# A change to a kernel

A Trainium2 kernel in raw Bass. Each change is traced through the code before it is run; then its result is given, and at the end why.

## The inputs

From the reference program:

~~~python
D_MODEL = 1024
BATCH = 1
SEQ = 256
DEPTH = 2
POOL_WINDOWS = (2, 4, 8, 16)
POOL_GROUP = 128
POOL_WIDTH = POOL_GROUP * len(POOL_WINDOWS)
ATTN_HEADS = 8
HEAD_DIM = 64
ATTN_WIDTH = ATTN_HEADS * HEAD_DIM
MOBA_BLOCK = 256
MOBA_TOPK = 3
Q_CHUNK = 64
RNN_BLOCKS = 10
RNN_BLOCK = 128
RNN_WIDTH = RNN_BLOCKS * RNN_BLOCK
RNN_CONV = 4
RG_C = 8.0
D_FF = 2816
FFN_CONV = 3
EPS = 1e-6
NEG_INF = -1e30
N_EVEN = (DEPTH + 1) // 2
N_ODD = DEPTH // 2
DEPTH_2 = 1
N_BRANCH = 4
D_MIX = D_MODEL // N_BRANCH
HEAD_A = 64
H_A = D_MIX // HEAD_A
LORA_W = 32
LORA_A = 32
LORA_V = 32
LORA_G = 64
LNX_EPS = 64e-5
CHUNK = 128
GROUP_B = 64
G_B = D_MIX // GROUP_B
CONV_K = 3
GROUP_D = 16
G_D = D_MIX // GROUP_D
N_STATE = 64
D_FF_2 = 4 * D_MODEL
LN_EPS = 1e-5
A_COLS = 3 * D_MIX + LORA_W + LORA_A + LORA_G
B_COLS = 2 * D_MIX
C_COLS = 3 * D_MIX
D_COLS = D_MIX
GATE_COLS = N_BRANCH * D_MODEL
OFF_B = A_COLS
OFF_C = OFF_B + B_COLS
OFF_D = OFF_C + C_COLS
OFF_G = OFF_D + D_COLS
def setup_inputs(seed=0):
    out = dict(first_inputs(seed))
    for name, value in second_inputs(seed + 1).items():
        if name != "x":
            out[name + "_2"] = value
    return out
def setup_inputs(seed=0):
    import zlib
    import numpy as np
    out = dict(_drawn_inputs(seed))
    spreads = {}
    factors = {'pa_q_gain': 5.107,
     'pa_k_gain': 5.546,
     'rg_conv_b': 2.992,
     'rg_b_a': 64.0,
     'rg_b_x': 47.717,
     'ffn_conv_b': 5.204,
     'rwkv_w2_2': 8.0,
     'rwkv_a0_2': 8.0,
     'rwkv_a2_2': 4.32,
     'rwkv_kk_2': 26.56,
     'rwkv_ka_2': 6.289,
     'rwkv_rk_2': 3.112,
     'rwkv_lnx_w_2': 8.0,
     'rwkv_lnx_b_2': 64.0,
     'sg_ln_w_2': 8.0,
     'sg_ln_b_2': 64.0,
     'sg_bs_2': 7.443,
     's5_a_re_2': 64.0,
     's5_a_im_2': 64.0,
     's5_b_re_2': 64.0,
     's5_b_im_2': 64.0,
     's5_c_re_2': 64.0,
     's5_c_im_2': 64.0,
     's5_log_dt_2': 64.0}
    for name, (base, spread) in spreads.items():
        noise = np.random.default_rng([zlib.crc32(name.encode()), seed]).standard_normal(out[name].shape)
        drawn = base * np.exp(spread * noise) if base else spread * noise
        out[name] = __import__('jax').numpy.asarray(drawn.astype(out[name].dtype))
    for name, factor in factors.items():
        out[name] = (out[name] * factor).astype(out[name].dtype)
    return out
~~~

## The kernel

This version passes the check below. Parts that the changes do not touch are left out, as marked.

~~~python
from contextlib import ExitStack
import concourse.bass as bass
import numpy as np
from concourse import mybir
F32 = mybir.dt.float32
F32R = mybir.dt.float32r
ALU = mybir.AluOpType
ACT = mybir.ActivationFunctionType
AX = mybir.AxisListType.X
MUL, ADD, SUB, MAX, MIN = ALU.mult, ALU.add, ALU.subtract, ALU.max, ALU.min
T = 256
TWO_PI = 6.283185307179586
# ... lines 13 to 21 left out
VOFF, NVEC = {}, 0
# ... lines 23 to 35 left out
def const_arrays():
# ... lines 37 to 44 left out
    hi = np.where(k <= q + 128, k - (q + 128), -1e34)
    c["dm"] = np.concatenate([lo, hi], 1)
    n = np.arange(1, 257)
    c["invc"] = np.tile(np.concatenate([1.0 / np.minimum(n, w) for w in (2, 4, 8, 16)]), (128, 1))
# ... lines 49 to 61 left out
    st = np.zeros((128, 4, 8))
# ... lines 63 to 65 left out
    return [np.concatenate([np.asarray(c[n], np.float32) for n, _ in names], 1) for names in (CONSTS, CONSTS2)]
def split8(nk):
# ... lines 68 to 86 stand in the diff
        for m in ms:
            k = 0
            for n in split8(nk):
                o.append((w, m, k, n))
                k += n
    ada = iter(range(24))
# ... lines 93 to 103 stand in the diff
        if m == 1:
# ... lines 105 to 119 left out
    for at in PLAN:
# ... lines 121 to 139 left out
NR, NS, AHEAD = 6, 5, 3
# ... lines 141 to 144 left out
        self.sem, self.n, self.at = sem, 0, {}
    def up(self, key, by=1):
        self.n += by
        self.at[key] = self.n
        return self.sem, by
    def alias(self, key):
        self.at[key] = self.n
    def wait_ge(self, e, key=None):
        if not Signal.dry:
            v, k = self.n if key is None else self.at[key], (id(e), id(self))
            if Signal.passed.get(k, 0) < v:
                Signal.passed[k] = v
                e.wait_ge(self.sem, v)
class Blank:
    def then_inc(self, *_):
        return self
# ... lines 161 to 164 left out
def build(nc, d, out):
    with ExitStack() as ctx:
        cnt = [0]
        def alloc(stack, name, shape, dt=F32):
            cnt[0] += 1
            return stack.enter_context(nc.sbuf_tensor(f"{name}_{cnt[0]}", shape, dt))
        def signal(name):
            return Signal(ctx.enter_context(nc.semaphore("s_" + name)))
        ps = [ctx.enter_context(nc.psum_tensor(f"ps{i}", [128, 512], F32)) for i in range(8)]
        cst = alloc(ctx, "cst", [128, NCONST])
        vec = alloc(ctx, "vec", [128, NVEC])
        x = alloc(ctx, "x", [128, 8, T])
        hh = alloc(ctx, "hh", [128, 8, T + 2], F32R)
        hl = alloc(ctx, "hl", [128, 8, T + 2], F32R)
# ... lines 179 to 183 left out
        rst = alloc(ctx, "rst", [128, T])
        sqa = alloc(ctx, "sqa", [128, T])
        sqt = alloc(ctx, "sqt", [128, 3, T])
        shw = alloc(ctx, "shw", [128, 3])
        dmy = alloc(ctx, "dmy", [128, 1])
        cosT = alloc(ctx, "cosT", [128, 8, T])
        sinT = alloc(ctx, "sinT", [128, 8, T])
# ... lines 191 to 194 left out
        sc32 = alloc(ctx, "sc32", [128, 8, 32])
        mrow = alloc(ctx, "mrow", [128, 512])
        st = ExitStack()
# ... lines 198 to 207 stand in the diff
        tb = alloc(st, "tb", [128, 16 + T])
# ... lines 209 to 217 stand in the diff
        hidl = [alloc(st, "hidl", [128, 22, T], F32R)] * 2
# ... lines 219 to 224 left out
        st = ExitStack()
# ... lines 226 to 235 left out
        st = ExitStack()
# ... lines 237 to 244 left out
        st = ExitStack()
# ... lines 246 to 254 left out
        N, NR_, MK = (alloc(s2, n, [128, 2, 4, 128]) for n in ("N", "NR", "MK"))
# ... lines 256 to 274 left out
        st = ExitStack()
# ... lines 276 to 287 left out
        X, Y, Q, NL = v4(bks), v4(ve), v4(kr), v4(al_)
        S0 = [ve[:, i, :].rearrange("p (j i) -> p j i", j=2) for i in range(4)]
# ... lines 290 to 295 stand in the diff
            n = dict(CONSTS)[name]
            return cst[:, COFF[name] + lo:COFF[name] + (n if hi is None else hi)]
        def P(name, i=0, n=1):
            return vec[:, VOFF[name] + i:VOFF[name] + i + n]
        def bc(name):
            return C(name).unsqueeze(1).to_broadcast([128, 4, 128])
        ones, blk, ident = C("ones"), C("blk"), C("ident")
        cpar = [s5p[:, n, :] for n in range(20)]
# ... lines 304 to 317 left out
        def tail(w, m, nk=8):
            return chunks(w, m, nk)[-1][0]
        gslot, turns, before, held = {}, 0, {}, [None] * 3
        for m, n in (at for at in PLAN if isinstance(at, tuple)):
            if n:
# ... lines 323 to 325 left out
                before[m, n] = held[i], held[j]
# ... lines 327 to 334 stand in the diff
        square, sum_v, sum_g, stat = signal("square"), signal("sum_dve"), signal("sum_pool"), signal("stat")
        mean, root, scaled, hhigh, hlow = (signal(n) for n in ("mean", "root", "scaled", "hhigh", "hlow"))
# ... lines 337 to 343 stand in the diff
        sv_act, sv_dve = signal("sconv_act"), signal("sconv_dve")
        sg_pe, sg_act, sg_dve = signal("sg_pe"), signal("sg_act"), signal("sg_dve")
        s5_pe, s5_act, s5_dve, s5_pool = signal("s5_pe"), signal("s5_act"), signal("s5_dve"), signal("s5_pool")
        rw_pe, rw_act, rw_dve = signal("rwkv_pe"), signal("rwkv_act"), signal("rwkv_dve")
        fin = signal("final")
        where = {}
# ... lines 350 to 353 left out
        def width(n):
# ... lines 355 to 360 stand in the diff
            freed = {}
            held = set()
            spin = [0]
            def mm(o, l, r, start=True, stop=True):
                return e.matmul(o, l, r, start=start, stop=stop)
            def take(key):
# ... lines 367 to 376 left out
            def give(key, s, ev):
                b = where[key]
                held.discard(b)
                freed[b] = s, ev
# ... lines 381 to 395 left out
            def project(w, ms, n):
                linear(w, ms, lambda k: (hh[:, k, 0:T], hl[:, k, 0:T]), 8, lambda k: hlow.wait_ge(e, (n, "scaled", k)))
# ... lines 398 to 415 left out
            def stats(n):
                p = take(("stat", n))
                (sum_g if n else sum_v).wait_ge(e, (n, 6))
                mm(p[:, 0:T], ones, sqa[:, :], True, False)
                square.wait_ge(e, (n, 7))
                mm(p[:, 0:T], ones, sqt[:, 2, :], False).then_inc(*stat.up(n))
                give(("stat", n), mean, n)
            def residual(n, w, nk, of, need, also=None):
                for ms in ([0, 1], [2], [3], [4], [5], [6], [7]) if nk == 8 else [[m] for m in range(8)]:
                    linear(w, ms, of, nk, need)
                    for m in ms:
                        give((w, m), resid, (n, m))
                        if also:
                            also(m)
# ... lines 430 to 448 left out
            def mod_turn():
                r, ada["late"] = ada["late"], None
                if r is not None:
                    p = take(("mod", r))
                    ada_act.wait_ge(e, r)
                    for q in range(4):
                        t = e.transpose(p[:, q * 128:q * 128 + 128], mrow[:, q * 128:q * 128 + 128], ident)
# ... lines 456 to 477 stand in the diff
                        at_act.wait_ge(e, ("v", 3))
                        for j in range(4):
# ... lines 480 to 540 stand in the diff
                early(n)
                for i, at in enumerate(EARLY[n]):
                    give(at, ff_dve, (l, "lift", i))
# ... lines 544 to 554 left out
                def also(m):
# ... lines 556 to 866 left out
        def scalar_program(e):
            split = [0]
            ada = [0]
            def act(o, i, func, scale=1.0, bias=0.0, acc=None):
                return e.activation(o, i, func, bias=bias, scale=scale, accum_out=acc)
# ... lines 872 to 881 left out
            def out_of(w, m, nk=8):
                through.wait_ge(e, tail(w, m, nk))
                return ps[where[w, m]][:, 0:T]
            def gather(n, m):
# ... lines 886 to 892 left out
                elif n:
                    stat.wait_ge(e, n - 1)
                act(sqt[:, 2 if m == 7 else m % 2, :], x[:, m, :], ACT.Square).then_inc(*square.up((n, m)))
                if m == 5 and n:
                    act(dmy[:, :], C("ones", 0, 1), ACT.Sqrt)
            def stats(n):
# ... lines 899 to 905 stand in the diff
                        ada_dve.wait_ge(e, "gsc")
                        sh = mod[:, 24 * (n - 4):24 * (n - 4) + 8].unsqueeze(2).to_broadcast([128, 8, 2])
                        act(hh[:, :, T:T + 2], sh, ACT.Copy).then_inc(*hhigh.up((n, "shift")))
                act(hh[:, m, 0:T], x[:, m, :], ACT.Copy, gain(n, m)).then_inc(*hhigh.up((n, m)))
            def h_tiles(n):
# ... lines 911 to 947 left out
            def s5_params():
# ... lines 949 to 963 left out
                for n in range(8):
# ... lines 965 to 967 left out
                    act(sinT[:, n, :], a, ACT.Sin, 6.283185).then_inc(*par_act.up(("sin", n)))
                    act(cosT[:, n, :], z, ACT.Sin, 6.283185).then_inc(*par_act.up(("cos", n)))
                    yield
            steps = s5_params()
            def pool_attn():
# ... lines 973 to 1044 stand in the diff
                        mod_step()
                residual(1, "pa_w_out", 8, also)
# ... lines 1047 to 1290 left out
            def relu_ffn():
# ... lines 1292 to 1296 left out
                for m in range(32):
# ... lines 1298 to 1302 left out
                    else:
                        if m > 3:
                            ff_dve.wait_ge(e, (2, "lo", m - 4))
                        act(r, out_of("ffn_w1", m), ACT.Relu).then_inc(*ff_act.up((2, "relu", m)))
                    ff_act.wait_ge(e, (2, "relu", m))
                    act(r, r, ACT.Square).then_inc(*ff_act.up((2, "sq", m)))
                    if m:
# ... lines 1310 to 1328 stand in the diff
            conv_ffn(1)
# ... lines 1330 to 1334 left out
        def vector_program(e):
            split = [0]
            ada = {"n": 0, "late": None}
            def tt(o, a, b, op):
                return e.tensor_tensor(o, a, b, op)
            def ts(o, a, s1, s2, op0, op1=None):
                return e.tensor_scalar(o, a, s1, None, op0) if s2 is None else e.tensor_scalar(o, a, s1, s2, op0, op1)
            def stt(o, a, s, b, op0, op1):
                return e.scalar_tensor_tensor(out=o, in0=a, scalar=s, in1=b, op0=op0, op1=op1)
            def low_of(lo, src, hi):
                return tt(lo, src, hi.bitcast(F32), SUB)
            def feed(c):
                while split[0] < min(c + AHEAD + 1, len(order)):
                    n = split[0]
                    split[0] += 1
                    if n in turn:
                        nk, j = order[n][3], turn[n] % NS
                        high.wait_ge(e, n)
                        low_of(wlo[j][:, 0:nk, :], ring[n % NR][:, 0:nk, :], whi[j][:, 0:nk, :]).then_inc(*low.up(n))
            def out_of(w, m, nk=8):
                through.wait_ge(e, tail(w, m, nk))
                return ps[where[w, m]][:, 0:T]
            def stats(n):
                stat.wait_ge(e, n)
                ts(rst[:, :], ps[where["stat", n]][:, 0:T], 1.0 / 1024, 1e-6, MUL, ADD).then_inc(*mean.up(n))
                root.wait_ge(e, n)
                e.reciprocal(rst[:, :], rst[:, :]).then_inc(*mean.up(("rst", n)))
# ... lines 1362 to 1386 left out
            def lift(o, n, i):
                w, m = EARLY[n][i]
                p = out_of(w, m)
                if n > 3:
                    e.tensor_copy(shw[:, i:i + 1], ps[where[w, m]][:, T:T + 1]).then_inc(*shifted.up((n, i)))
                return tt(o, p, rst[:, :], MUL)
# ... lines 1393 to 1414 left out
            def mod_step():
                n = ada["n"]
                ada["n"] += 1
                feed(number["ada_w", n, 1])
                if n % 8 == 7:
                    ada["late"] = n // 8
# ... lines 1421 to 1433 left out
            def s5_params():
# ... lines 1435 to 1495 left out
                for n in range(8):
# ... lines 1497 to 1508 left out
                    ts(z, a, 0.25, None, ADD).then_inc(*par_dve.up(("z", n)))
                    round_off(z, tmp).then_inc(*par_dve.up(("cos", n)))
                    yield
# ... lines 1512 to 1592 stand in the diff
                    if m == 0:
                        mod_step()
# ... lines 1595 to 2012 left out
            def relu_ffn():
# ... lines 2014 to 2017 left out
                def low_of_hid(m):
                    ff_act.wait_ge(e, (2, "hi", m))
                    low_of(hid2l[:, m, :], zz[:, m % 4, :], hid2h[:, m, :]).then_inc(*ff_dve.up((2, "lo", m)))
                for m in range(32):
                    feed(tail("ffn_w1", m))
                    if m:
# ... lines 2024 to 2042 stand in the diff
            conv_ffn(1)
            for _ in steps:
# ... lines 2045 to 2049 left out
            for k in range(8):
                stt(x[:, k, :], x[:, k, :], P("final_g", k), rst[:, :], MUL, MUL).then_inc(*fin.up(k))
        def gpsimd_program(e):
            def add_squares(n):
                for m in range(1, 7):
# ... lines 2055 to 2060 stand in the diff
                rg_act.wait_ge(e, ("i", m))
                e.tensor_tensor(ii[:, m, :], ii[:, m, :], xr[:, m, :], MUL).then_inc(*rg_pool.up(("ix", m)))
            add_squares(3)
            add_squares(4)
# ... lines 2065 to 2073 stand in the diff
                    if n - NR in turn:
                        low.wait_ge(e, n - NR)
                    else:
                        through.wait_ge(e, n - NR)
                if w == "rg_w_out":
                    src, dst = d[w][k], ring[i][:, :, :].rearrange("p a b -> p (a b)")
                elif w == "ada_w":
                    r, c = (m % 8) * 128, (m // 8) * 2048 + k * 1024
                    src, dst = d[w][r:r + 128, c:c + 1024], ring[i][:, :, :].rearrange("p a b -> p (a b)")
                else:
                    src, dst = d[w][m, :, k:k + nk, :], ring[i][:, 0:nk, :]
                e.dma_start(dst, src).then_inc(*landed[i].up(n, 16))
            for m in range(8):
                fin.wait_ge(e, m)
                e.dma_start(out[:, m, :], x[:, m, :]).then_inc(*x_out.up("all", 16))
# ... lines 2089 to 2095 stand in the diff
            program(Blank())
        Signal.dry, Signal.passed = False, {}
# ... lines 2098 to 2139 left out
    o["pa_w_in"] = tiles(a["pa_w_in"][0])
    o["pool_w"] = a["pa_pool_w"][0].transpose(1, 0, 2)
    o["pa_w_out"] = tiles(a["pa_w_out"][0])
    o["rg_w_in"] = tiles(a["rg_w_in"][0])
# ... lines 2144 to 2149 left out
    o["w_in"] = tiles(a["w_in_2"][0])
# ... lines 2151 to 2175 left out
~~~

## The check

Each version is built for the chip and then run in the instruction-level simulator with its race detector on. The run must end, and the outputs must be finite and agree with the reference within bounds. A version can fail by a data race, a semaphore race, a deadlock, NaN or inf, wrong values, a read of memory that it has not written, or a refusal by the build. The simulator fills memory that was never written with NaN and refuses most reads of bytes that still belong to an earlier tile.

## Change 1, to the kernel above

~~~diff
--- before.py
+++ after.py
@@ -68,19 +68,23 @@
     n = -(-nk // 8)
     return [nk // n + (i < nk % n) for i in range(n)]
 ADA_IN = ((), (2, 5, 8, 11, 14, 17, 19, 21))
-ADA_PA = (3, 4, 5, 6, 7, 8, 9)
 ADA_RG = ((5, 7, 9), (1, 3, 5, 7, 8))
 YW = ((0, 2), (2, 2), (4, 2), (6, 4))
 EARLY = [
-    [("pa_w_in", 4), ("pa_w_in", 5), ("pa_w_in", 6)],
+    [("pa_w_in", 4)],
     [("ffn_w_in0", 0), ("ffn_w_in0", 22), ("ffn_w_in0", 1)],
     [("rg_w_in", 10), ("rg_w_in", 11), ("rg_w_in", 12)],
     [("ffn_w_in1", 0), ("ffn_w_in1", 22), ("ffn_w_in1", 1)],
     [("w_in", 6), ("w_in", 2), ("w_in", 3)],
     [("ffn_w1", 0), ("ffn_w1", 1), ("ffn_w1", 2)],
 ]
-HEAD_NORMS = {8: (), 9: (), 10: (0, 1), 11: (2, 3), 12: (4,), 13: (5,), 14: (6,), 15: (7,)}
 RI = ((), (), (), (), (), (), (0, 1), (2, 3), (4, 5), (6,), (7,), (8,), (9,)) + ((),) * 7
+ATTN = [
+    4, 8, 5, 9, 6, ("N", 0), 10, ("B", 0), 7, ("S", 0), 11, ("S", 1), ("P", 0), 12, ("N", 1), ("S", 2), ("P", 1), ("T", 0),
+    13, ("B", 1), ("S", 3), ("P", 2), ("T", 1), ("A",), 14, ("S", 4), ("P", 3), ("T", 2), 15, ("S", 5), ("P", 4), ("T", 3), ("A",),
+    3, ("V",), ("S", 6), ("P", 5), ("T", 4), 2, ("O", 0), ("S", 7), ("P", 6), ("T", 5), ("A",), 1, ("O", 1), ("P", 7), ("T", 6),
+    ("A",), 0, ("T", 7), ("O", 2), ("G", 3), ("A",), ("G", 2), ("A",), ("O", 3), ("G", 1), ("A",), ("G", 0),
+]
 def weight_order():
     o = []
     def whole(w, nk, ms):
@@ -93,11 +97,10 @@
     def columns():
         n = next(ada)
         o.extend(("ada_w", n, z, 0) for z in range(2))
-    whole("pa_w_in", 8, range(4, 16))
-    for i in range(11):
-        if 1 <= i < 5:
-            whole("pa_w_in", 8, (i - 1,))
-        if i in ADA_PA:
+    for at in ATTN:
+        if isinstance(at, int):
+            whole("pa_w_in", 8, (at,))
+        elif at[0] == "A":
             columns()
     for m in range(8):
         whole("pa_w_out", 8, (m,))
@@ -198,10 +201,8 @@
         u = alloc(st, "u", [128, 4, 16 + T])
         qk = alloc(st, "qk", [128, 8, T])
         sq = alloc(st, "sq", [128, 4, T])
-        rq = alloc(st, "rq", [128, 2, T])
         vf = alloc(st, "vf", [128, 4, T])
         vt = alloc(st, "vt", [128, 2, 512])
-        pa = alloc(st, "pa", [128, 8, T])
         pah = alloc(st, "pah", [128, 8, T], F32R)
         pal = alloc(st, "pal", [128, 8, T], F32R)
         ta = alloc(st, "ta", [128, 16 + T])
@@ -209,9 +210,12 @@
         pw = alloc(st, "pw", [128, 4, 128])
         gq = alloc(st, "gq", [128, 1])
         cst2 = alloc(st, "cst2", [128, 1408])
-        L = alloc(st, "L", [128, 3, 384])
-        PT = alloc(st, "PT", [128, 3, 384])
-        sm = alloc(st, "sm", [128, 3, 8])
+        L = alloc(st, "L", [128, 8, 384])
+        PT = alloc(st, "PT", [128, 8, 384])
+        sm = alloc(st, "sm", [128, 8, 8])
+        tk = alloc(st, "tk", [128, 3, 4])
+        iv = alloc(st, "iv", [128, 2, 16])
+        ivk = alloc(st, "ivk", [128, 2, 2, 128])
         st.close()
         st = ExitStack()
         hidh = [alloc(st, "hidh", [128, 22, T], F32R)] * 2
@@ -290,6 +294,7 @@
         U0, SA, R, BT, o_ = fr, ld, aa, cs, fk
         fg, yb, yc, yd = (yin[:, 2 * n:2 * n + 2, :] for n in range(4))
         ga = cosT
+        dms = [a[:, :, :].rearrange("p a t -> p (a t)")[:, q * 384:q * 384 + 384] for a, q in [(cosT, q) for q in range(5)] + [(sinT, q) for q in range(3)]]
         lifted = {6: At[:, 0, :], 2: At[:, 1, :], 3: Rt[:, 0, :]}
         gt = [sqa[:, :], sqt[:, 2, :], rst[:, :]]
         def C(name, lo=0, hi=None):
@@ -327,8 +332,8 @@
                 held[i] = ("sum", m, n)
                 if n == 3:
                     held[j] = ("both", m)
-        xin = [signal(f"x_in{m}") for m in range(8)]
-        vecs_in, ones_in, consts_in, pool_in = (signal(n) for n in ("vecs_in", "ones_in", "consts_in", "pool_in"))
+        xin = [signal(f"x_in{m}") for m in range(2)]
+        gains_in, vecs_in, ones_in, consts_in, pool_in = (signal(n) for n in ("gains_in", "vecs_in", "ones_in", "consts_in", "pool_in"))
         wab_in, lora_in, s5_in, sg_in, x_out = (signal(n) for n in ("wab_in", "lora_in", "s5_in", "sg_in", "x_out"))
         landed = [signal(f"landed{i}") for i in range(NR)]
         high, low, through = signal("high"), signal("low"), signal("through")
@@ -337,7 +342,7 @@
         modded, resid, plain, shifted = signal("modded"), signal("resid"), signal("plain"), signal("shifted")
         ada_pe, ada_act, ada_dve = signal("ada_pe"), signal("ada_act"), signal("ada_dve")
         par_act, par_dve = signal("s5par_act"), signal("s5par_dve")
-        at_pe, at_act, at_dve = signal("attn_pe"), signal("attn_act"), signal("attn_dve")
+        at_pe, at_act, at_dve, at_pool = signal("attn_pe"), signal("attn_act"), signal("attn_dve"), signal("attn_pool")
         ff_act, ff_dve = signal("ffn_act"), signal("ffn_dve")
         rg_pe, rg_act, rg_dve, rg_pool = signal("rg_pe"), signal("rg_act"), signal("rg_dve"), signal("rg_pool")
         mx_act, mx_dve = signal("mix_act"), signal("mix_dve")
@@ -355,6 +360,9 @@
             return T + 2 if n > 3 else T
         def first(n):
             return chunks(*EARLY[n][0], 8)[0][0]
+        def qk_tile(c):
+            j = c % 4
+            return c - 4, j // 2, 2 * (j % 2) + (c > 7)
         def pair(a, b):
             return lambda k: (a[:, k, :], b[:, k, :])
         def tensor_program(e):
@@ -456,22 +464,47 @@
                     t.then_inc(*ada_pe.up(r))
                     give(("mod", r), ada_dve, ("mod", r))
             def pool_attn():
-                def head_norm(i):
-                    p = take(("hn", i))
-                    at_act.wait_ge(e, ("sq", i))
-                    mm(p[:, 0:T], blk, sq[:, i % 4, :]).then_inc(*at_pe.up(("hn", i)))
-                    give(("hn", i), at_dve, ("hm", i))
-                    if i > 2:
-                        give(("pa_w_in", 4 + i), at_dve, ("qk", i))
-                early(0)
-                for i in range(3):
-                    give(("pa_w_in", 4 + i), at_dve, ("lift", i))
-                for ms in ([7, 8], [9], [10], [11], [12], [13], [14], [15]):
-                    project("pa_w_in", ms, 0)
-                    for i in HEAD_NORMS[ms[-1]]:
-                        head_norm(i)
-                    if ms[0] > 11:
-                        give(("pa_w_in", ms[0]), at_act, ("v", ms[0] - 12))
+                def column(c):
+                    linear("pa_w_in", [c], pair(hh[:, :, 0:T], hl[:, :, 0:T]), 8, lambda k: hlow.wait_ge(e, (0, k)))
+                    if c < 4:
+                        give(("pa_w_in", c), at_dve, ("u", c))
+                    elif c < 12:
+                        give(("pa_w_in", c), at_act, ("qk", c - 4))
+                    else:
+                        give(("pa_w_in", c), at_act, ("v", c - 12))
+                    if c == 8:
+                        row_stats()
+                def row_stats():
+                    p = take(("stat", 0))
+                    sum_v.wait_ge(e, (0, 6))
+                    square.wait_ge(e, (0, 7))
+                    mm(p[:, 0:T], ones, sqa[:, :], True, False)
+                    mm(p[:, 0:T], ones, sqt[:, 2, :], False)
+                    for z in range(2):
+                        zs = slice(z * 128, z * 128 + 128)
+                        mm(p[:, T + 2 * z:T + 2 * z + 2], sqa[:, zs], ones[:, 0:2], True, False)
+                        t = mm(p[:, T + 2 * z:T + 2 * z + 2], sqt[:, 2, zs], ones[:, 0:2], False)
+                    t.then_inc(*stat.up(0))
+                    give(("stat", 0), at_dve, "var")
+                def sums(g):
+                    p = take(("n", g))
+                    for j in range(2):
+                        for c in (4, 8):
+                            c += 2 * g + j
+                            a = qk_tile(c)[2]
+                            at_act.wait_ge(e, ("sq", c))
+                            for z in range(2):
+                                t = mm(p[:, z * 8 + 2 * a:z * 8 + 2 * a + 2], sq[:, a, z * 128:z * 128 + 128], blk[:, 0:128:64])
+                    t.then_inc(*at_pe.up(("n", g)))
+                    give(("n", g), at_dve, ("hm", g))
+                def spread(g):
+                    p = take(("b", g))
+                    at_act.wait_ge(e, ("ivk", g))
+                    for j in range(2):
+                        for z in range(2):
+                            t = mm(p[:, j * T + z * 128:j * T + z * 128 + 128], ivk[:, z, j, :], ident)
+                    t.then_inc(*at_pe.up(("b", g)))
+                    give(("b", g), at_dve, ("k", 2 * g + 1))
                 def values():
                     for z in range(2):
                         p = take(("vt", z))
@@ -480,61 +513,50 @@
                             t = e.transpose(p[:, j * 128:j * 128 + 128], vf[:, j, z * 128:z * 128 + 128], ident)
                         t.then_inc(*at_pe.up(("vt", z)))
                         give(("vt", z), at_act, ("vt", z))
-                def pool(g):
-                    project("pa_w_in", [g], 0)
-                    give(("pa_w_in", g), at_act, ("u", g))
                 def pool_out(g):
                     p = take(("po", g))
-                    at_dve.wait_ge(e, ("pool", g))
+                    at_pool.wait_ge(e, ("pool", g))
                     pool_in.wait_ge(e, "all")
                     mm(p[:, 0:T], pw[:, g, :], vf[:, g, :]).then_inc(*at_pe.up(("po", g)))
-                    give(("po", g), at_act, ("pa", g))
+                    give(("po", g), at_dve, ("pal", g))
                 def scores(hd):
                     j, r = hd // 2, 64 * (hd % 2)
                     p = take(("s", hd))
                     qh, kh = qk[r:r + 64, j, :], qk[r:r + 64, 4 + j, :]
-                    at_dve.wait_ge(e, ("qk", 7))
+                    at_act.wait_ge(e, ("qk", j))
+                    at_dve.wait_ge(e, ("k", j))
                     mm(p[:, 0:128], qh[:, 0:128], kh[:, 0:128])
                     mm(p[:, 128:384], qh[:, 128:256], kh).then_inc(*at_pe.up(("s", hd)))
                     give(("s", hd), at_dve, ("L", hd))
                 def turn_p(hd):
-                    z = hd % 3
                     p = take(("t", hd))
                     at_dve.wait_ge(e, ("P", hd))
                     for n in range(3):
-                        t = e.transpose(p[:, n * 128:(n + 1) * 128], L[:, z, n * 128:(n + 1) * 128], ident)
+                        t = e.transpose(p[:, n * 128:(n + 1) * 128], L[:, hd, n * 128:(n + 1) * 128], ident)
                     t.then_inc(*at_pe.up(("t", hd)))
                     give(("t", hd), at_act, ("PT", hd))
-                def values_of(hd):
-                    r, z = 64 * (hd % 2), hd % 3
-                    o = take(("o", hd))[r:r + 64, :]
+                def values_of(j):
+                    p = take(("o", j))
                     at_act.wait_ge(e, ("vt", 1))
-                    at_act.wait_ge(e, ("PT", hd))
-                    mm(o[:, 0:256], vt[:, 0, hd * 64:hd * 64 + 64], PT[:, z, 0:256], True, False)
-                    mm(o[:, 128:256], vt[:, 1, hd * 64:hd * 64 + 64], PT[:, z, 256:384], False).then_inc(*at_pe.up(("o", hd)))
-                    give(("o", hd), at_dve, ("o", hd))
-                for i in range(11):
-                    if i == 1:
-                        values()
-                    if i < 8:
-                        scores(i)
-                    if 1 <= i < 5:
-                        pool(i - 1)
-                    if 1 <= i < 9:
-                        turn_p(i - 1)
-                    if 2 <= i < 6:
-                        pool_out(i - 2)
-                    if 2 <= i < 10:
-                        values_of(i - 2)
-                    if i in ADA_PA:
-                        mod_step()
+                    for v in range(2):
+                        hd = 2 * j + v
+                        o = p[64 * v:64 * v + 64, :]
+                        at_act.wait_ge(e, ("PT", hd))
+                        mm(o[:, 0:256], vt[:, 0, hd * 64:hd * 64 + 64], PT[:, hd, 0:256], True, False)
+                        t = mm(o[:, 128:256], vt[:, 1, hd * 64:hd * 64 + 64], PT[:, hd, 256:384], False)
+                    t.then_inc(*at_pe.up(("o", j)))
+                    give(("o", j), at_dve, ("pal", 4 + j))
+                part = {"N": sums, "B": spread, "S": scores, "P": lambda hd: None, "T": turn_p, "V": values, "O": values_of, "G": pool_out, "A": mod_step}
+                for at in ATTN:
+                    if isinstance(at, int):
+                        column(at)
+                    else:
+                        part[at[0]](*at[1:])
                 def also(m):
                     mod_turn()
                     if m == 0:
                         mod_step()
-                def need(k):
-                    at_dve.wait_ge(e, ("pal", k) if k < 4 else ("al", 2 * (k - 4) + 1))
-                residual(1, "pa_w_out", 8, pair(pah, pal), need, also)
+                residual(1, "pa_w_out", 8, pair(pah, pal), lambda k: at_dve.wait_ge(e, ("pal", k)), also)
             def conv_ffn(l):
                 w = f"ffn_w_in{l}"
                 n = 2 * l + 1
@@ -899,7 +921,7 @@
                 mean.wait_ge(e, n)
                 act(rst[:, :], rst[:, :], ACT.Sqrt).then_inc(*root.up(n))
             def high_of_h(n, m):
-                last_h = {1: ("pa_w_in", 3), 2: ("ffn_w_in0", 43), 3: ("rg_w_in", 9), 4: ("ffn_w_in1", 43), 5: ("w_in", 26)}
+                last_h = {1: ("pa_w_in", 0), 2: ("ffn_w_in0", 43), 3: ("rg_w_in", 9), 4: ("ffn_w_in1", 43), 5: ("w_in", 26)}
                 if n and m == 0:
                     through.wait_ge(e, tail(*last_h[n]))
                     if n > 3:
@@ -973,72 +995,58 @@
                 e.dma_start(cst2[:, :], d["cst2"]).then_inc(*pool_in.up("invc", 16))
                 e.dma_start(pw[:, :, :], d["pool_w"]).then_inc(*pool_in.up("all", 16))
                 e.dma_start(cst[:, 384:], d["cst"][:, 384:]).then_inc(*consts_in.up("all", 16))
-                def head_norm(i):
-                    r = rq[:, i % 2, :]
-                    at_dve.wait_ge(e, ("hm", i))
-                    act(r, r, ACT.Sqrt).then_inc(*at_act.up(("hr", i)))
-                def square_of(i):
-                    if i > 3:
-                        at_pe.wait_ge(e, ("hn", i - 4))
-                    if i < 3:
-                        at_dve.wait_ge(e, ("lift", i))
-                    src = qk[:, i, :] if i < 3 else out_of("pa_w_in", 4 + i)
-                    act(sq[:, i % 4, :], src, ACT.Square).then_inc(*at_act.up(("sq", i)))
-                h_tiles(0)
-                for i in range(3):
-                    square_of(i)
-                for ms in ([7, 8], [9], [10], [11], [12], [13], [14], [15]):
-                    feed(tail("pa_w_in", ms[-1]))
-                    for m in ms:
-                        if m < 12:
-                            square_of(m - 4)
-                    for i in HEAD_NORMS[ms[-1]]:
-                        head_norm(i)
-                    if ms[0] > 11:
-                        act(vf[:, ms[0] - 12, :], out_of("pa_w_in", ms[0]), ACT.Copy).then_inc(*at_act.up(("v", ms[0] - 12)))
+                def column(c):
+                    feed(tail("pa_w_in", c))
+                    if 3 < c < 12:
+                        g, a = qk_tile(c)[1:]
+                        if g:
+                            at_pe.wait_ge(e, ("n", 0))
+                        act(sq[:, a, :], out_of("pa_w_in", c), ACT.Square).then_inc(*at_act.up(("sq", c)))
+                        at_dve.wait_ge(e, "gq")
+                        act(qk[:, c - 4, :], out_of("pa_w_in", c), ACT.Copy, gq[:, :] if c < 8 else P("k_gain")).then_inc(*at_act.up(("qk", c - 4)))
+                    elif c > 11:
+                        act(vf[:, c - 12, :], out_of("pa_w_in", c), ACT.Copy).then_inc(*at_act.up(("v", c - 12)))
+                    if c == 8:
+                        stats(0)
+                        act(tk[:, 1, :], tk[:, 0, :], ACT.Sqrt).then_inc(*at_act.up("root"))
+                def sums(g):
+                    at_dve.wait_ge(e, ("hm", g))
+                    act(iv[:, g, :], iv[:, g, :], ACT.Sqrt).then_inc(*at_act.up(("hr", g)))
+                    if g == 0:
+                        act(cpar[15], P("c", 0, 8), ACT.Sigmoid).then_inc(*ada_act.up("sig"))
+                def spread(g):
+                    at_dve.wait_ge(e, ("iv", g))
+                    if g:
+                        at_pe.wait_ge(e, ("b", 0))
+                    for z in range(2):
+                        i = iv[:, g, z * 8:z * 8 + 8].rearrange("p (j s) -> p j s", j=2)[:, :, 2:4].unsqueeze(3).to_broadcast([128, 2, 2, 64])
+                        t = act(ivk[:, z, :, :].rearrange("p j (s d) -> p j s d", s=2), i, ACT.Copy)
+                    t.then_inc(*at_act.up(("ivk", g)))
                 def values():
                     for z in range(2):
+                        at_dve.wait_ge(e, "tk")
                         at_pe.wait_ge(e, ("vt", z))
-                        act(vt[:, z, :], ps[where["vt", z]][:, :], ACT.Copy).then_inc(*at_act.up(("vt", z)))
+                        act(vt[:, z, :], ps[where["vt", z]][:, :], ACT.Copy, tk[:, 1, 2 * z:2 * z + 1]).then_inc(*at_act.up(("vt", z)))
                 def scores(hd):
-                    z = hd % 3
-                    s = sm[:, z, :]
+                    s = sm[:, hd, :]
                     at_dve.wait_ge(e, ("max", hd))
-                    act(L[:, z, 0:128], L[:, z, 0:128], ACT.Exp, bias=s[:, 0:1], acc=s[:, 2:3])
-                    act(L[:, z, 128:384], L[:, z, 128:384], ACT.Exp, bias=s[:, 1:2], acc=s[:, 3:4]).then_inc(*at_act.up(("exp", hd)))
-                def pool(g):
-                    feed(tail("pa_w_in", g))
-                    act(u[:, g, 16:], out_of("pa_w_in", g), ACT.Copy).then_inc(*at_act.up(("u", g)))
+                    act(L[:, hd, 0:128], L[:, hd, 0:128], ACT.Exp, bias=s[:, 0:1], acc=s[:, 2:3])
+                    act(L[:, hd, 128:384], L[:, hd, 128:384], ACT.Exp, bias=s[:, 1:2], acc=s[:, 3:4]).then_inc(*at_act.up(("exp", hd)))
                 def turn_p(hd):
-                    z = hd % 3
                     at_pe.wait_ge(e, ("t", hd))
-                    if hd > 2:
-                        at_pe.wait_ge(e, ("o", hd - 3))
-                    act(PT[:, z, :], ps[where["t", hd]][:, 0:384], ACT.Copy).then_inc(*at_act.up(("PT", hd)))
+                    act(PT[:, hd, :], ps[where["t", hd]][:, 0:384], ACT.Copy).then_inc(*at_act.up(("PT", hd)))
                 def pool_out(g):
                     at_pe.wait_ge(e, ("po", g))
-                    act(pa[:, g, :], ps[where["po", g]][:, 0:T], ACT.Copy, P("pool_scale", g)).then_inc(*at_act.up(("pa", g)))
-                    at_act.wait_ge(e, ("pa", g))
-                    act(pah[:, g, :], pa[:, g, :], ACT.Copy).then_inc(*at_act.up(("pah", g)))
-                def values_of(hd):
-                    j, r = 4 + hd // 2, 64 * (hd % 2)
-                    at_dve.wait_ge(e, ("o", hd))
-                    act(pah[r:r + 64, j, :], pa[r:r + 64, j, :], ACT.Copy).then_inc(*at_act.up(("ah", hd)))
-                for i in range(11):
-                    if i == 1:
-                        values()
-                    if i < 8:
-                        scores(i)
-                    if 1 <= i < 5:
-                        pool(i - 1)
-                    if 1 <= i < 9:
-                        turn_p(i - 1)
-                    if 2 <= i < 6:
-                        pool_out(i - 2)
-                    if 2 <= i < 10:
-                        values_of(i - 2)
-                    if i in ADA_PA:
-                        mod_step()
+                    act(pah[:, g, :], ps[where["po", g]][:, 0:T], ACT.Copy, P("pool_scale", g)).then_inc(*at_act.up(("pah", g)))
+                def values_of(j):
+                    at_pe.wait_ge(e, ("o", j))
+                    act(pah[:, 4 + j, :], ps[where["o", j]][:, 0:T], ACT.Copy).then_inc(*at_act.up(("pah", 4 + j)))
+                part = {"N": sums, "B": spread, "S": scores, "P": lambda hd: None, "T": turn_p, "V": values, "O": values_of, "G": pool_out, "A": mod_step}
+                for at in ATTN:
+                    if isinstance(at, int):
+                        column(at)
+                    else:
+                        part[at[0]](*at[1:])
                 def also(m):
                     next(steps, None)
                     if m == 0:
@@ -1310,19 +1318,25 @@
                         high_of(m - 1)
                 high_of(31)
                 residual(6, "ffn_w2", 32)
+            e.dma_start(vec[:, 0:32], d["vec"][:, 0:32]).then_inc(*gains_in.up("all", 16))
             e.dma_start(cst[:, 0:384], d["cst"][:, 0:384]).then_inc(*ones_in.up("all", 16))
-            vecs_in.wait_ge(e, "all")
+            e.dma_start(vec[:, 32:], d["vec"][:, 32:]).then_inc(*vecs_in.up("all", 16))
+            at_dve.wait_ge(e, "dummy")
+            act(dmy[:, :], dmy[:, :], ACT.Sqrt).then_inc(*at_act.up("dummy"))
+            gains_in.wait_ge(e, "all")
             for m in range(8):
-                xin[m].wait_ge(e, m)
+                xin[m // 4].wait_ge(e, m // 4)
                 high_of_h(0, m)
-            feed(-4)
+                if m == 3:
+                    feed(-4)
+            feed(-3)
             for m in range(4):
                 gather(0, m)
             feed(-2)
             for m in range(4, 8):
                 gather(0, m)
             feed(first(0))
-            act(cpar[15], P("c", 0, 8), ACT.Sigmoid).then_inc(*ada_act.up("sig"))
+            vecs_in.wait_ge(e, "all")
             pool_attn()
             conv_ffn(0)
             rglru()
@@ -1512,81 +1526,74 @@
                 par_act.wait_ge(e, ("cos", 7))
             steps = s5_params()
             def pool_attn():
-                e.memset(u[:, :, 0:16], 0.0)
-                e.memset(ta[:, 0:16], 0.0)
-                e.memset(tb[:, 0:16], 0.0).then_inc(*at_dve.up("zeros"))
                 ts(gq[:, :], P("q_gain"), 0.125, None, MUL).then_inc(*at_dve.up("gq"))
-                def head_norm(i):
-                    r = rq[:, i % 2, :]
-                    at_pe.wait_ge(e, ("hn", i))
-                    if i > 1:
-                        at_dve.wait_ge(e, ("qk", i - 2))
-                    ts(r, ps[where["hn", i]][:, 0:T], 1.0 / 64, 1e-6, MUL, ADD).then_inc(*at_dve.up(("hm", i)))
-                    at_act.wait_ge(e, ("hr", i))
-                    e.reciprocal(r, r).then_inc(*at_dve.up(("hi", i)))
+                def column(c):
+                    feed(tail("pa_w_in", c))
+                    if c < 4:
+                        mean.wait_ge(e, ("rst", 0))
+                        tt(u[:, c, 16:], out_of("pa_w_in", c), rst[:, :], MUL).then_inc(*at_dve.up(("u", c)))
+                    if c == 8:
+                        row_stats()
+                def row_stats():
+                    p = ps[where["stat", 0]]
+                    stat.wait_ge(e, 0)
+                    ts(rst[:, :], p[:, 0:T], 1.0 / 1024, 1e-6, MUL, ADD).then_inc(*mean.up(0))
+                    ts(tk[:, 0, :], p[:, T:T + 4], 1.0 / 1024, 1e-6, MUL, ADD).then_inc(*at_dve.up("var"))
                     at_dve.wait_ge(e)
-                    p = qk[:, i, :] if i < 3 else out_of("pa_w_in", 4 + i)
-                    stt(qk[:, i, :], p, gq[:, :] if i < 4 else P("k_gain"), r, MUL, MUL).then_inc(*at_dve.up(("qk", i)))
-                h_tiles(0)
-                for i in range(3):
-                    lift(qk[:, i, :], 0, i).then_inc(*at_dve.up(("lift", i)))
-                for ms in ([7, 8], [9], [10], [11], [12], [13], [14], [15]):
-                    feed(tail("pa_w_in", ms[-1]))
-                    for i in HEAD_NORMS[ms[-1]]:
-                        head_norm(i)
-                def pool(g):
-                    feed(tail("pa_w_in", g))
-                    cur = u[:, g, :]
-                    at_act.wait_ge(e, ("u", g))
-                    for w in range(g + 1):
-                        s = 1 << w
-                        nxt = (ta, tb)[w % 2]
-                        at_dve.wait_ge(e)
-                        tt(nxt[:, 16:], cur[:, 16:], cur[:, 16 - s:16 + T - s], ADD).then_inc(*at_dve.up(("sum", g, w)))
-                        cur = nxt
-                    pool_in.wait_ge(e, "all")
+                    ts(tk[:, 2, :], tk[:, 0, :], 1e-6, None, MUL).then_inc(*at_dve.up("eps"))
+                    root.wait_ge(e, 0)
+                    e.reciprocal(rst[:, :], rst[:, :]).then_inc(*mean.up(("rst", 0)))
+                    at_act.wait_ge(e, "root")
+                    e.reciprocal(tk[:, 1, :], tk[:, 1, :]).then_inc(*at_dve.up("tk"))
+                def sums(g):
+                    at_pe.wait_ge(e, ("n", g))
+                    at_dve.wait_ge(e, "eps")
+                    for z in range(2):
+                        t = ts(iv[:, g, z * 8:z * 8 + 8], ps[where["n", g]][:, z * 8:z * 8 + 8], 1.0 / 64, tk[:, 2, 2 * z:2 * z + 1], MUL, ADD)
+                    t.then_inc(*at_dve.up(("hm", g)))
+                    at_act.wait_ge(e, ("hr", g))
+                    e.reciprocal(iv[:, g, :], iv[:, g, :]).then_inc(*at_dve.up(("iv", g)))
+                    if g == 0:
+                        ada_act.wait_ge(e, "sig")
+                        tt(cpar[15], cpar[15], P("c", 0, 8), MUL).then_inc(*ada_dve.up("silu"))
+                        ada_dve.wait_ge(e)
+                        e.tensor_copy(sc32[:, :, :], cpar[15].unsqueeze(2).to_broadcast([128, 8, 32])).then_inc(*ada_dve.up("sc32"))
+                def spread(g):
+                    at_pe.wait_ge(e, ("b", g))
+                    for v in range(2):
+                        j = 2 * g + v
+                        at_act.wait_ge(e, ("qk", 4 + j))
+                        tt(qk[:, 4 + j, :], ps[where["b", g]][:, v * T:v * T + T], qk[:, 4 + j, :], MUL).then_inc(*at_dve.up(("k", j)))
+                def scores(hd):
+                    s, p = sm[:, hd, :], ps[where["s", hd]]
+                    g, a = hd // 4, 4 * (hd // 2 % 2) + hd % 2
+                    at_pool.wait_ge(e, ("dm", hd))
+                    at_dve.wait_ge(e, ("iv", g))
+                    at_pe.wait_ge(e, ("s", hd))
+                    stt(L[:, hd, 0:128], p[:, 0:128], iv[:, g, a:a + 1], dms[hd][:, 0:128], MUL, ADD)
+                    stt(L[:, hd, 128:384], p[:, 128:384], iv[:, g, 8 + a:9 + a], dms[hd][:, 128:384], MUL, ADD).then_inc(*at_dve.up(("L", hd)))
                     at_dve.wait_ge(e)
-                    tt(cur[:, 16:], cur[:, 16:], cst2[:, 384 + g * T:384 + (g + 1) * T], MUL).then_inc(*at_dve.up(("mean", g)))
-                    at_dve.wait_ge(e)
-                    at_act.wait_ge(e, ("vt", 1))
-                    tt(vf[:, g, :], cur[:, 16:], u[:, g, 16:], SUB).then_inc(*at_dve.up(("pool", g)))
-                def scores(hd):
-                    z = hd % 3
-                    s = sm[:, z, :]
-                    slope = 2.0 ** (-8.0 * (hd + 1) / 8)
-                    at_pe.wait_ge(e, ("s", hd))
-                    pool_in.wait_ge(e, "all")
-                    if hd > 2:
-                        at_pe.wait_ge(e, ("t", hd - 3))
-                    stt(L[:, z, :], cst2[:, 0:384], slope, ps[where["s", hd]][:, 0:384], MUL, ADD).then_inc(*at_dve.up(("L", hd)))
-                    at_dve.wait_ge(e)
-                    e.tensor_reduce(s[:, 0:1], L[:, z, 0:128], AX, MAX, negate=True)
-                    e.tensor_reduce(s[:, 1:2], L[:, z, 128:384], AX, MAX, negate=True).then_inc(*at_dve.up(("max", hd)))
+                    e.tensor_reduce(s[:, 0:1], L[:, hd, 0:128], AX, MAX, negate=True)
+                    e.tensor_reduce(s[:, 1:2], L[:, hd, 128:384], AX, MAX, negate=True).then_inc(*at_dve.up(("max", hd)))
+                def softmax(hd):
+                    s = sm[:, hd, :]
                     at_act.wait_ge(e, ("exp", hd))
                     e.reciprocal(s[:, 4:6], s[:, 2:4]).then_inc(*at_dve.up(("inv", hd)))
                     at_dve.wait_ge(e)
-                    ts(L[:, z, 0:128], L[:, z, 0:128], s[:, 4:5], None, MUL)
-                    ts(L[:, z, 128:384], L[:, z, 128:384], s[:, 5:6], None, MUL).then_inc(*at_dve.up(("P", hd)))
+                    ts(L[:, hd, 0:128], L[:, hd, 0:128], s[:, 4:5], None, MUL)
+                    ts(L[:, hd, 128:384], L[:, hd, 128:384], s[:, 5:6], None, MUL).then_inc(*at_dve.up(("P", hd)))
                 def pool_out(g):
                     at_act.wait_ge(e, ("pah", g))
-                    low_of(pal[:, g, :], pa[:, g, :], pah[:, g, :]).then_inc(*at_dve.up(("pal", g)))
-                def values_of(hd):
-                    j, r = 4 + hd // 2, 64 * (hd % 2)
-                    at_pe.wait_ge(e, ("o", hd))
-                    e.tensor_copy(pa[r:r + 64, j, :], ps[where["o", hd]][r:r + 64, 0:256]).then_inc(*at_dve.up(("o", hd)))
-                    at_act.wait_ge(e, ("ah", hd))
-                    low_of(pal[r:r + 64, j, :], pa[r:r + 64, j, :], pah[r:r + 64, j, :]).then_inc(*at_dve.up(("al", hd)))
-                for i in range(11):
-                    if i < 8:
-                        scores(i)
-                    if 1 <= i < 5:
-                        pool(i - 1)
-                    if 2 <= i < 6:
-                        pool_out(i - 2)
-                    if 2 <= i < 10:
-                        values_of(i - 2)
-                    if i in ADA_PA:
-                        mod_step()
+                    stt(pal[:, g, :], ps[where["po", g]][:, 0:T], P("pool_scale", g), pah[:, g, :].bitcast(F32), MUL, SUB).then_inc(*at_dve.up(("pal", g)))
+                def values_of(j):
+                    at_act.wait_ge(e, ("pah", 4 + j))
+                    low_of(pal[:, 4 + j, :], ps[where["o", j]][:, 0:T], pah[:, 4 + j, :]).then_inc(*at_dve.up(("pal", 4 + j)))
+                part = {"N": sums, "B": spread, "S": scores, "P": softmax, "T": lambda hd: None, "V": lambda: None, "O": values_of, "G": pool_out, "A": mod_step}
+                for at in ATTN:
+                    if isinstance(at, int):
+                        column(at)
+                    else:
+                        part[at[0]](*at[1:])
                 def also(m):
                     next(steps, None)
                     mod_turn()
@@ -2024,19 +2031,19 @@
                         low_of_hid(m - 1)
                 low_of_hid(31)
                 residual(6, "ffn_w2", 32)
-            vecs_in.wait_ge(e, "all")
+            e.memset(dmy[:, :], 1.0).then_inc(*at_dve.up("dummy"))
+            gains_in.wait_ge(e, "all")
             for m in range(8):
                 low_of_h(0, m)
-            feed(-3)
+                if m == 3:
+                    feed(-3)
+            feed(-2)
             for m in range(1, 7):
                 add_squares(0, m)
                 if m == 2:
                     feed(-1)
             feed(first(0))
-            ada_act.wait_ge(e, "sig")
-            tt(cpar[15], cpar[15], P("c", 0, 8), MUL).then_inc(*ada_dve.up("silu"))
-            ada_dve.wait_ge(e)
-            e.tensor_copy(sc32[:, :, :], cpar[15].unsqueeze(2).to_broadcast([128, 8, 32])).then_inc(*ada_dve.up("sc32"))
+            vecs_in.wait_ge(e, "all")
             pool_attn()
             conv_ffn(0)
             rglru()
@@ -2055,6 +2062,28 @@
                     square.wait_ge(e, (n, m))
                     sum_g.wait_ge(e)
                     e.tensor_tensor(sqa[:, :], sqa[:, :], sqt[:, m % 2, :], ADD).then_inc(*sum_g.up((n, m)))
+            def pooled(g):
+                cur = u[:, g, :]
+                at_dve.wait_ge(e, ("u", g))
+                for w in range(g + 1):
+                    s = 1 << w
+                    nxt = (ta, tb)[w % 2]
+                    at_pool.wait_ge(e)
+                    e.tensor_tensor(nxt[:, 16:], cur[:, 16:], cur[:, 16 - s:16 + T - s], ADD).then_inc(*at_pool.up(("sum", g, w)))
+                    cur = nxt
+                at_pool.wait_ge(e)
+                e.tensor_tensor(cur[:, 16:], cur[:, 16:], cst2[:, 384 + g * T:384 + (g + 1) * T], MUL).then_inc(*at_pool.up(("mean", g)))
+                at_pool.wait_ge(e)
+                at_pe.wait_ge(e, ("vt", 1))
+                e.tensor_tensor(vf[:, g, :], cur[:, 16:], u[:, g, 16:], SUB).then_inc(*at_pool.up(("pool", g)))
+            e.memset(u[:, :, 0:16], 0.0)
+            e.memset(ta[:, 0:16], 0.0)
+            e.memset(tb[:, 0:16], 0.0).then_inc(*at_pool.up("zeros"))
+            pool_in.wait_ge(e, "invc")
+            for hd in range(8):
+                e.tensor_scalar(dms[hd], cst2[:, 0:384], 2.0 ** -(hd + 1), None, MUL).then_inc(*at_pool.up(("dm", hd)))
+            for g in (3, 2, 1, 0):
+                pooled(g)
             add_squares(1)
             add_squares(2)
             for m in range(10):
@@ -2065,9 +2094,8 @@
             add_squares(5)
             add_squares(6)
         def sync_program(e):
-            e.dma_start(vec[:, :], d["vec"]).then_inc(*vecs_in.up("all", 16))
-            for m in range(8):
-                e.dma_start(x[:, m, :], d["xT"][:, m, :]).then_inc(*xin[m].up(m, 16))
+            for m in range(2):
+                e.dma_start(x[:, 4 * m:4 * m + 4, :], d["xT"][:, 4 * m:4 * m + 4, :]).then_inc(*xin[m].up(m, 16))
             for n, (w, m, k, nk) in enumerate(order):
                 i = n % NR
                 if n >= NR:
@@ -2089,7 +2117,7 @@
             x_out.wait_ge(e, "all")
         signals = (*xin, *landed, vecs_in, ones_in, consts_in, pool_in, wab_in, lora_in, s5_in, sg_in, x_out, high, low, through,
                    square, sum_v, sum_g, stat, mean, root, scaled, hhigh, hlow, modded, resid, plain, shifted, ada_pe, ada_act, ada_dve,
-                   par_act, par_dve, at_pe, at_act, at_dve, ff_act, ff_dve, rg_pe, rg_act, rg_dve, rg_pool, mx_act, mx_dve,
+                   par_act, par_dve, at_pe, at_act, at_dve, at_pool, gains_in, ff_act, ff_dve, rg_pe, rg_act, rg_dve, rg_pool, mx_act, mx_dve,
                    sv_act, sv_dve, sg_pe, sg_act, sg_dve, s5_pe, s5_act, s5_dve, s5_pool, rw_pe, rw_act, rw_dve, fin)
         Signal.dry = True
         for program in (tensor_program, vector_program, scalar_program, gpsimd_program, sync_program):
~~~

### Trace

1. Hunks in order.
   - `ATTN` replaces `ADA_PA`/`HEAD_NORMS` and drives the order of weights and engine work. `EARLY[0]` shrinks to one tile.
   - `rq` and `pa` go. `L`, `PT` and `sm` grow to 8 slots. `tk`, `iv` and `ivk` are new.
   - `dms` views lie on `cosT`/`sinT`.
   - `xin` falls to 2 semaphores; `gains_in` and `at_pool` are added.
   - PE gets `column`, `row_stats`, `sums`, `spread` and paired `values_of`.
   - ACT gets the same parts and two `vec` DMAs.
   - DVE gets the matching parts, with the mean-square reciprocal inside `row_stats`.
   - GpSimd gets `pooled` and the `dms` scaling.
   - SP loads `x` in two DMAs.

2. Input loads. Does every read of `x` and `vec` wait for its DMA? ACT waits `xin[m // 4]` at key `m // 4`, and each semaphore has one DMA. `gains_in` covers columns 0:32 and `vecs_in` the rest, each on its own semaphore. `VOFF` is left out, so whether the first gains lie below 32 is not visible. ACT and DVE both wait `vecs_in` before `pool_attn`.

3. `dmy`. DVE memsets it and raises at_dve to 1; ACT waits "dummy" before its in-place Sqrt. Next, `gq` raises at_dve to 2, and ACT waits "gq" before using `gq[:, :]`. Closed by those two waits.

4. Squares. `qk_tile(4)` = (0, 0, 0), 8 gives slot 1, 5 slot 2, 9 slot 3, 6 slot 0 with g = 1. Can 6 overwrite slot 0 while PE reads it? ACT does `at_pe.wait_ge(e, ("n", 0))` first. Deadlock? PE runs `column(6)` then `sums(0)`, and `sums(0)` needs squares 4, 8, 5 and 9 only, all earlier on ACT. The wait can be met.

5. `row_stats` on PE. The bank takes columns 0:256 for the row sum, then 256:258 and 258:260. Each start clears the has_written bits of the bank, but each pair is finished before the next start, and clearing does not erase data. The last `t` carries `stat.up(0)`; PE matmuls complete in order. Values are sound.

6. `row_stats` on DVE and its reader on ACT, at c = 8 (the second column). DVE issues:
   - `ts(rst[:, :], ...).then_inc(*mean.up(0))`
   - `ts(tk[:, 0, :], p[:, T:T + 4], ...).then_inc(*at_dve.up("var"))`, raising at_dve to 3.

   ACT issues `stats(0)`, whose body is `mean.wait_ge(e, n)` and the Sqrt on `rst`, then `act(tk[:, 1, :], tk[:, 0, :], ACT.Sqrt)`. What orders that read after the write of `tk[:, 0, :]`? The increment seen is `mean.up(0)`, attached to the instruction before the one that writes `tk`. ACT's last at_dve wait is "gq", value 2, below 3.

7. Could another wait cover "var"? ACT's `feed(tail("pa_w_in", 8))` stands before `stats(0)`, and DVE's feed for the column also precedes `row_stats`, so nothing there can follow "var". ACT's out_of waits are on `through`, raised by PE. `root.up(0)` goes the other way. The only listed waiters on "var" are the bank release for PE and DVE's own `at_dve.wait_ge(e)`. So a write on DVE and a read on ACT of `tk[:, 0, :]` have no order. The Trainium skill's architecture page says engines run in parallel and synchronize only through semaphores; the time ACT spends on `rst` is no order. A data race stands.

8. GpSimd start. `pool_in.wait_ge(e, "invc")` waits for 16, but ACT has issued both the `cst2` DMA ("invc") and the `pw` DMA ("all", 32) on one semaphore, back to back. Can `pw` increments fill the 16? The DMA page says that two DMAs in flight sharing a semaphore can pass such a wait early, and that completion is not FIFO per issuing engine. Before the change all printed waits used "all". So this wait is also unsafe on the chip. Whether the simulator treats two DMAs of one queue as ordered is not shown.

9. `dms`. `cosT` holds 2048 values, 5 × 384 = 1920 fit; `sinT` takes 1152. DVE waits `("dm", hd)` before `scores`. `s5_params` rewrites these later, after DVE's scores in program order; ACT's writes there follow inputs made by DVE, though the exact waits are left out. Slope 2^-(hd+1) equals the old formula.

10. `pooled`. u[g] is awaited through at_dve ("u", g), order 3, 2, 1, 0 in both ATTN and GpSimd. `vf[:, g, :]` is overwritten after `at_pe` ("vt", 1), when the transposes have read it. Each add follows an `at_pool` wait on all earlier work. The operands are SBUF, legal for GpSimd. PE waits `("pool", g)`.

11. Keys and values. `spread` reads `ivk` after ("ivk", g), and for g = 1 ACT waits ("b", 0) before rewriting. `sums` on DVE waits "eps" before `tk[:, 2, :]`. `vt` scaling waits "tk". `values_of` puts heads in partitions 0:64 and 64:128, separate quadrants, so the starts do not clear each other. ACT reads the bank first, then DVE after ("pah", 4 + j): no bank collision.

12. Space: `L` and `PT` add 15,360 bytes and `rq`/`pa` free 10,240; the union total is left out.

13. Weighing. Two ordering faults remain. The `tk[:, 0, :]` read is unordered on every schedule and rests on fully printed lines. The "invc" wait may be met earlier in time, but calling it a fault in this check depends on how same-queue DMA increments are modelled. The forecast is a data race on `tk`, with a semaphore race on `pool_in` as the second choice.

Verdict before the run: it fails with a data race (chance of passing: 6 in 100).

### Result

The version failed with a data race.

~~~text
RaceCondition: Single-core race (core 0)
READ(tk_51) without proper synchronization with prior op WRITE(tk_51) which is DVE instruction #23, but this READ is only synchronized with DVE instructions through #22.
Prior Instruction I-3114 : DVE TensorScalarPtr out=[dt.float32@tk_51_set:[[12, 128], [1, 4]]] in=[dt.float32@ps2_set+256:[[512, 128], [1, 4]], 0.0009765625, 0.000001] op0=AluOpType.mult reverse0=False op1=AluOpType.add reverse1=False apply_transpose=False is_tensor_scalar_addr=False is_scalar_tensor_tensor=False is_tensor_tensor_scan=False negate_second_output=False  update:S[s_attn_dve]++1
Current Instruction I-906 : ACT Activation out=[dt.float32@tk_51_set+4:[[12, 128], [1, 4]]] in=[dt.float32@tk_51_set:[[12, 128], [1, 4]], 0, 1, 0] func=ActivationFunctionType.Sqrt  update:S[s_attn_act]++1
~~~

## Trying a fix

Steps 6 and 7 found this fault: the READ is the ACT Sqrt of `tk[:, 0, :]`, I-906, and DVE instruction #23 is I-3114, whose at_dve increment is "var". The `mean` increment of key 0 covers DVE only through #22. Step 8's early "invc" wait is mended too.

~~~diff
--- before.py
+++ after.py
@@ -1009,4 +1009,5 @@
                     if c == 8:
                         stats(0)
+                        at_dve.wait_ge(e, "var")
                         act(tk[:, 1, :], tk[:, 0, :], ACT.Sqrt).then_inc(*at_act.up("root"))
                 def sums(g):
@@ -2080,5 +2081,5 @@
             e.memset(ta[:, 0:16], 0.0)
             e.memset(tb[:, 0:16], 0.0).then_inc(*at_pool.up("zeros"))
-            pool_in.wait_ge(e, "invc")
+            pool_in.wait_ge(e, "all")
             for hd in range(8):
                 e.tensor_scalar(dms[hd], cst2[:, 0:384], 2.0 ** -(hd + 1), None, MUL).then_inc(*at_pool.up(("dm", hd)))
~~~

"var" is attached to the write of `tk[:, 0, :]`, so the ACT Sqrt now follows it. DVE raises it before it waits for `root` or "root", so no cycle arises. GpSimd now waits for 32, the whole count of both DMAs, which ACT issues without waiting for GpSimd. No tile or semaphore is added. The remaining risk is a second fault hidden by the first, above all in left-out waits around `dms`, the bank order and the reused tiles. Chance of passing: 77 in 100.

The patched version passed the check.

The pass confirms that the `tk` wait closes the reported race; the patched version was not run on a chip. It cures the fault and keeps the change. The `pool_in` hunk was not tested alone, so the pass does not prove that it was needed. It gives up an overlap: GpSimd's `dms` scaling, which reads only `cst2`, now also waits for the `pw` DMA. A semaphore of its own for `pw` would keep that overlap.

## Why change 1 failed

The deciding rule is in the Trainium skill's architecture page: engines run in parallel and only semaphores order them, so an increment vouches for its own instruction and not for the next one. Before the change `stats` wrote one result, `rst`, and ACT waited for exactly that write; `tk` did not exist. A chip could therefore read `tk` before it is written. ACT's preceding Sqrt over `rst` may hide this by time but orders nothing.

The trace in hindsight. The forecast was right, by the real cause. Step 6 decided it, and step 7 closed the other ways in which ACT could have been ordered behind the write.

Step 8's doubt about "invc" is not settled by the runs: the first stopped at `tk`, and the patched version already waits for "all". By rule it was a fault: the `pw` increments were ordered neither after the wait for 16 nor after the `cst2` increments that it counted, since ACT issued the two DMAs back to back with no wait between them.

Step 2 (where the gains lie in `vec`), step 9 (the waits before `s5_params` rewrites `dms`) and step 12 (the space total) rested on left-out lines; the pass of the patched version speaks for them, for the first two in the simulator only.

To carry over. When a change adds a second result next to an already signalled one, check that the reader on another engine waits for the increment of the new write itself, or for one that is ordered after that write, and not for that of the instruction just before it.
